# A change to a kernel

A Trainium2 kernel in raw Bass. Each change is traced through the code before it is run; then its result is given, and at the end why.

## The inputs

From the reference program:

~~~python
D_MODEL = 1024
BATCH = 1
SEQ = 256
DEPTH = 1
MLA_HEADS = 8
MLA_Q_RANK = 384
MLA_KV_RANK = 256
MLA_NOPE = 64
MLA_ROPE = 32
MLA_V = 64
ROPE_BASE = 10000.0
DIFF_HEADS = 4
DIFF_D = 64
IN_SPLITS = (MLA_Q_RANK, MLA_KV_RANK, MLA_ROPE,
             2 * DIFF_HEADS * DIFF_D, 2 * DIFF_HEADS * DIFF_D, DIFF_HEADS * 2 * DIFF_D)
IN_WIDTH = sum(IN_SPLITS)
IN_OFFSETS = tuple(int(v) for v in np.cumsum(IN_SPLITS)[:-1])
REL_BUCKETS = 32
REL_MAX_DIST = 128
MEM_LEN = 256
MEM_HEADS = 4
MEM_HEAD_DIM = D_MODEL // MEM_HEADS
D_FF = 2816
Q_BLOCK = 128
ALPHA = (2.0 * DEPTH) ** 0.25
BETA = (8.0 * DEPTH) ** -0.25
LN_EPS = 1e-5
RMS_EPS = 1e-6
DEPTH_2 = 2
HEAD_DIM = 64
N_HEADS = D_MODEL // HEAD_DIM
HEADS_A = (N_HEADS * 3) // 8
HEADS_B = N_HEADS // 4
HEADS_C = N_HEADS - HEADS_A - HEADS_B
D_A = HEADS_A * HEAD_DIM
D_B = HEADS_B * HEAD_DIM
D_C = HEADS_C * HEAD_DIM
D_MIX = D_A + D_B + D_C
D_PROJ = 2 * D_A + 2 * D_B + 3 * D_C
CONV_A_WIDTH = 31
CONV_C_WIDTH = 3
def setup_inputs(seed=0):
    out = dict(first_inputs(seed))
    for name, value in second_inputs(seed + 1).items():
        if name != "x":
            out[name + "_2"] = value
    for name, value in third_inputs(seed + 2).items():
        if name != "x":
            out[name + "_3"] = value
    return out
def setup_inputs(seed=0):
    import zlib
    import numpy as np
    out = dict(_drawn_inputs(seed))
    spreads = {}
    factors = {'q_norm_g': 8.0,
     'kv_norm_g': 8.0,
     'lam_q1': 3.017,
     'lam_k1': 4.56,
     'lam_q2': 2.973,
     'lam_k2': 4.108,
     'diff_norm_g': 3.338,
     'b_gate': 4.084,
     'norm1_g_3': 8.0,
     'q_norm_g_3': 8.0,
     'k_norm_g_3': 8.0,
     'conv_b_3': 8.0,
     'd_skip_3': 200.0,
     'ssd_norm_g_3': 8.0,
     'norm2_g_3': 8.0,
     'w_peer_q_3': 3.755,
     'peer_keys1_3': 3.769,
     'peer_keys2_3': 3.819,
     'peer_u_3': 4.098,
     'peer_v_3': 3.735}
    for name, (base, spread) in spreads.items():
        noise = np.random.default_rng([zlib.crc32(name.encode()), seed]).standard_normal(out[name].shape)
        drawn = base * np.exp(spread * noise) if base else spread * noise
        out[name] = __import__('jax').numpy.asarray(drawn.astype(out[name].dtype))
    for name, factor in factors.items():
        out[name] = (out[name] * factor).astype(out[name].dtype)
    return out
~~~

## The kernel

This version passes the check below. Parts that the changes do not touch are left out, as marked.

~~~python
import math
from contextlib import ExitStack
import numpy as np
import concourse.bass as bass
from concourse import mybir
from concourse.alu_op_type import AluOpType as ALU
F32 = mybir.dt.float32
F32R = mybir.dt.float32r
U32 = mybir.dt.uint32
ACT = mybir.ActivationFunctionType
AX = mybir.AxisListType
P = 128
D = 1024
SEQ = 256
NT = SEQ // P
# ... lines 16 to 18 left out
RING = 4
# ... lines 20 to 37 left out
NKEY = 128
class Stage:
    def __init__(self, kind, slot, tile, cols, ends, split, widths=(), nk=0):
        self.kind, self.slot, self.tile, self.cols, self.split = kind, slot, tile, cols, split
# ... lines 42 to 46 left out
def plan():
    stages = {}
    slot = tile = 0
# ... lines 50 to 52 left out
        slot, tile = slot + len(cols), tile + len(ends)
    def tok(name, nk, widths, split=True):
# ... lines 55 to 61 left out
    def rows(name, nk, split=False):
        add(name, "rows", [SLOT] * nk, [nk, nk], split)
    def feat(name, ntile, split=True):
# ... lines 65 to 101 left out
    cols, order, run_end, count = [], [], [], [0, 0]
# ... lines 103 to 114 left out
STAGES, NSLOT, COLS, ORDER, RUN_END = plan()
# ... lines 116 to 123 left out
K_ID, K_UT, K_IOTA = 0, 128, 256
# ... lines 125 to 139 left out
NA, NB = 24, 12
N0 = NA + NB
def peer_up(f):
    return f if f <= N0 else N0 + 1 + 3 * (f - N0 - 1) if f <= 2 * N0 else 4 * N0 + 1 + 2 * (f - 2 * N0 - 1)
def peer_down(f):
    if f < N0:
        return N0 + 1 + 3 * f + 2
    if f < 2 * N0:
        return N0 + 1 + 3 * (f - N0) + 1
    return 2 * NKEY - 1 if f == NKEY - 1 else 4 * N0 + 1 + 2 * (f - 2 * N0) + 1
# ... lines 150 to 153 left out
        slot, c0 = s.slot, 0
# ... lines 155 to 223 left out
        at = 0
# ... lines 225 to 291 left out
def build(nc, wstream, rows, mixrow, cols, diag, consts, relb, keys, x_tok, xT_in, memT_in, ws, out, tbuf):
    ctx = ExitStack()
    with ctx:
# ... lines 295 to 297 left out
        def S(name):
            if name not in sems:
                sems[name] = ctx.enter_context(nc.semaphore(name))
            return sems[name]
        ring = sb("ring", [P, RING, SLOT])
        res = sb("res", [P, NT, D])
# ... lines 304 to 312 left out
        psum = ctx.enter_context(nc.psum_tensor("psum", [P, 8, HALF], F32))
        ident, ut, iota = kc[:, K_ID:K_ID + P], kc[:, K_UT:K_UT + P], kc[:, K_IOTA:K_IOTA + P]
# ... lines 315 to 336 left out
        def wait_lin(eng, g):
            if g > 0:
                for t in range(NT):
                    eng.wait_ge(S(f"lin_out{t}"), g)
# ... lines 341 to 352 left out
        class Splitter:
# ... lines 354 to 356 left out
            def one(self, o, turn=0):
                eng, s = self.eng, self.slots[o]
                w = COLS[s]
                raw, hi = ring[:, s % RING, 0:w], wpair[:, 0, o % PAIRS, 0:w]
                if self.high:
                    eng.wait_ge(S(f"loaded{s % RING}"), 16 * (s // RING + 1) + 16 * (LOOP // RING) * turn)
                    if o >= PAIRS:
                        eng.wait_ge(S("w_used"), o - PAIRS + 1 + LOOP * turn)
                    eng.copy(hi, raw).then_inc(S("w_hi"), 1)
                else:
                    eng.wait_ge(S("w_hi"), o + 1 + LOOP * turn)
                    eng.tensor_tensor(wpair[:, 1, o % PAIRS, 0:w], raw, hi.bitcast(F32), ALU.subtract)\
                       .then_inc(S("w_lo"), 1)
# ... lines 370 to 401 left out
        class Chain:
            def __init__(self, eng, name):
                self.eng, self.sem, self.n = eng, S(name), 0
            def mark(self, ins):
                ins.then_inc(self.sem, 1)
                self.n += 1
            def wait(self, but=0):
                if self.n > but:
                    self.eng.wait_ge(self.sem, self.n - but)
            def __call__(self, ins):
                self.mark(ins)
                self.wait()
# ... lines 414 to 477 left out
        def pe_feat(pe, name, src, after=None, middle=None, between=lambda i: None, where=None):
# ... lines 479 to 499 left out
        def pe_transpose(pe, name, srcs, ready=None, first=0):
            for i, group in enumerate(srcs, first):
# ... lines 502 to 506 left out
                for j, src in enumerate(group):
                    r = src.shape[-1]
                    mm = pe.transpose(psum[0:r, 6 + q % 2, j * P:(j + 1) * P], src, ident)
# ... lines 510 to 576 left out
        def pe_ffn(pe, name):
# ... lines 578 to 592 left out
            def down(f, i=0):
# ... lines 594 to 598 left out
                for nn in range(2):
                    for t in range(NT):
                        products(pe, bank(s.tile + nn, t), [hpair[:, a, (f0 + f) % 2, tt(t)] for a in (0, 1)],
                                 part(w, slice(nn * HALF, (nn + 1) * HALF)), f == 0, False,
                                 "down_done" if nn + t == 2 else None)
                hold(slot)
            body, head = LOOP // 3, 2
            turns = (n - head - 1) // body
# ... lines 607 to 610 left out
            with pe.Fori(0, turns) as i:
                for f in range(head, head + body):
                    up(f + 1, i)
                    down(f, i)
            for f in range(head + turns * body, n - 1):
                up(f + 1)
# ... lines 617 to 625 stand in the diff
                products(pe, bank(s.tile + nn, t), [hpair[:, a, (h + j) % 2, tt(t)] for a in (0, 1)],
                         part(ws_[j], slice(nn * HALF, (nn + 1) * HALF)), False, j == 1,
                         f"lin_done{t}" if j == 1 else None)
            for slot in slots:
                hold(slot)
        H0 = FT0["peer"]
        D0 = H0 - 2 * (H0 // NF)
        def pe_peer_up(pe, f, i=0, step=0, ks=range(KD)):
            s = STAGES["peer"]
            slot = s.slot + peer_up(f)
            if ks[0] == 0:
                pe.wait_ge(S("hid_act"), H0 + f - 1 + step * i)
# ... lines 638 to 646 left out
        def pe_peer_down(pe, h, f, i=0, step=0):
            s = STAGES["peer"]
            slot = s.slot + peer_down(f)
            w = weights(pe, slot, i)
            pe.wait_ge(S("hid_out"), H0 + h + 1 + step * i)
            for nn in range(2):
                for t in range(NT):
                    products(pe, bank(s.tile + nn, t), [hpair[:, a, h % 2, tt(t)] for a in (0, 1)],
                             part(w, slice(nn * HALF, (nn + 1) * HALF)), h == 0, False,
                             "down_done" if nn + t == 2 else None)
            hold(slot)
        def pe_peer(pe):
            def round3(k, i=0):
                pe_peer_up(pe, N0 + 1 + k, i, 4)
                pe_peer_down(pe, 2 * k, N0 + k, i, 8)
                pe_peer_down(pe, 2 * k + 1, k, i, 8)
            def round2(f, i=0):
                pe_peer_up(pe, f + 1, i, 6)
                pe_peer_down(pe, f, f, i, 6)
            pe_peer_up(pe, N0)
            for k in range(4):
                round3(k)
            with pe.Fori(0, N0 // 4 - 2) as i:
                for k in range(4, 8):
                    round3(k, i)
            for k in range(N0 - 4, N0):
                round3(k)
            with pe.Fori(0, (NKEY - 2 - 2 * N0) // 6) as i:
                for f in range(2 * N0, 2 * N0 + 6):
# ... lines 676 to 682 stand in the diff
            return small[:, 512 + (f % 2) * SEQ:512 + (f % 2 + 1) * SEQ]
        def loop_tiles(eng, split, name, step):
            n, per = NF, 3
            o = ORDER[STAGES[name].slot][1]
            body, head = LOOP // per, 2
            turns = (n - head - 1) // body
            def turn(f, i=0):
                step(f, i)
                if f < n - 1:
                    for k in range(per * (f + 1), per * (f + 2)):
                        split.one(o + k, i)
# ... lines 694 to 696 left out
            with eng.Fori(0, turns) as i:
                for f in range(head, head + body):
                    turn(f, i)
            for f in range(head + turns * body, n):
# ... lines 701 to 731 left out
        def act_peer(act, split):
            o = ORDER[STAGES["peer"].slot][1]
            def gelu(f, read, i=0, step=0):
                act.wait_ge(S("hid_done"), H0 + f + 1 + step * i)
                if read is not None:
                    act.wait_ge(S("hid_out"), read)
                act.activation(gated(f), psum[:, 4 + f % 2, 0:SEQ], ACT.Gelu).then_inc(S("hid_act"), 1)
            def consumed(f):
                return H0 + 2 * (f - 2 - N0) + 1 if f < 2 * N0 + 2 else H0 + f - 1
            def round3(k, i=0, slots=3):
                f = N0 + 1 + k
                gelu(f, consumed(f) + 8 * i if k > 0 else None, i, 4)
                for j in range(slots):
                    split.one(o + N0 + 4 + 3 * k + j, i)
            def round2(f, i=0, slots=2):
                gelu(f + 1, consumed(f + 1) + 6 * i, i, 6)
                for j in range(slots):
                    split.one(o + 4 * N0 + 1 + 2 * (f + 1 - 2 * N0) + j, i)
            gelu(N0, None)
            split.to(o + N0 + 4)
            for k in range(4):
                round3(k)
            with act.Fori(0, N0 // 4 - 2) as i:
                for k in range(4, 8):
                    round3(k, i)
            for k in range(N0 - 4, N0):
                round3(k, 0, 3 if k < N0 - 1 else 2)
            round2(2 * N0)
            turns = (NKEY - 3 - 2 * N0) // 6
# ... lines 761 to 768 stand in the diff
                return H0 + k + 1 + (max(0, k - NA) if k < N0 else NB)
            def weight(f):
                return wexp[:, :, bass.ds(f - NA, 1)].rearrange("p s o -> p (s o)")
            def fresh_tile(k, h, i, wi, hi, step):
                f = N0 + k
                dve.wait_ge(S("hid_act"), H0 + f + 1 + step * i)
# ... lines 775 to 778 left out
                dve_halves(dve, h, whole(h), H0 + h + 1 + hi * i)
            def early_tile(k, i, wi):
# ... lines 781 to 790 left out
                dve_halves(dve, h, src, H0 + h + 1 + 8 * i)
            def round3(k, i=0):
                wi = 4 if k + 1 < NA else 8
                for j in range(2):
                    split.one(o + N0 + 4 + 3 * k + j, i)
                fresh_tile(k + 1, 2 * k + 2, i, wi, 8, 4)
                early_tile(k + 1, i, wi)
                split.one(o + N0 + 6 + 3 * k, i)
            def round2(f, i=0, slots=2):
                fresh_tile(f - N0, f, i, 6, 6, 6)
                for j in range(slots):
                    split.one(o + 4 * N0 + 1 + 2 * (f + 1 - 2 * N0) + j, i)
            split.to(o + N0 + 4)
# ... lines 804 to 813 left out
            for k in range(N0 - 5, N0 - 1):
                round3(k)
            for j in range(2):
                split.one(o + N0 + 4 + 3 * (N0 - 1) + j)
            turns = (NKEY - 2 - 2 * N0) // 6
            with dve.Fori(0, turns) as i:
                for f in range(2 * N0, 2 * N0 + 6):
                    round2(f, i)
            for f in range(2 * N0 + 6 * turns, NKEY):
                round2(f, 0, 2 if f < NKEY - 2 else NKEY - 1 - f)
# ... lines 824 to 837 left out
        def halves(h):
            return slice(h * HALF, (h + 1) * HALF)
        class Rows:
            def __init__(self, dve, chain, stage, scale):
                self.dve, self.chain, self.s, self.scale = dve, chain, STAGES[stage], scale
            def add(self, t, h):
                r = res[:, t, halves(h)]
                self.dve.wait_ge(S(f"lin_done{t}"), self.s.tile + h + 1)
                self.dve.scalar_tensor_tensor(out=r, in0=bank(self.s.tile + h, t), scalar=self.scale, in1=r, op0=ALU.mult,
                                              op1=ALU.add).then_inc(S(f"lin_out{t}"), 1)
            def added(self, t, h=1):
                self.dve.wait_ge(S(f"lin_out{t}"), self.s.tile + h + 1)
            def stats(self, t, h):
                self.added(t, h)
                self.chain.mark(self.dve.bn_stats(bst[:, t, 6 * h:6 * h + 6], res[:, t, halves(h)]))
            def spread(self, t, eps):
                self.chain.wait()
# ... lines 855 to 859 left out
            def rms(self, name, t, h, dst):
                self.dve.scalar_tensor_tensor(out=dst[:, t, halves(h)], in0=res[:, t, halves(h)],
                                              scalar=rstd[:, t:t + 1], in1=row_of(name)[:, halves(h)], op0=ALU.mult,
                                              op1=ALU.mult).then_inc(S("normed"), 1)
            def layer(self, name, t, h):
                r, row = res[:, t, halves(h)], row_of(name)
                self.chain(self.dve.scalar_tensor_tensor(out=r, in0=r, scalar=mv[:, t, 0:1], in1=row[:, halves(h)],
                                                         op0=ALU.subtract, op1=ALU.mult))
                self.dve.scalar_tensor_tensor(out=r, in0=r, scalar=rstd[:, t:t + 1], in1=row[:, D:][:, halves(h)],
# ... lines 869 to 871 left out
            def row_used(self, name):
                self.normed(name, 1)
                self.dve.nop().then_inc(S("row_used"), 1)
        def dve_rms(dve, rows, name, joint):
# ... lines 876 to 880 left out
            rows.added(0)
# ... lines 882 to 885 left out
        def dve_rms_last(dve, rows, name):
            rows.added(1)
# ... lines 888 to 915 left out
        def act_sqrt(act, name):
            i = NORMS.index(name)
            act.activation(spare, eps_col, ACT.Sqrt)
            for t in range(NT):
                one = slice(t, t + 1)
                if name in LAYER:
                    act.wait_ge(S("norm_ms"), 2 * LAYER.index(name) + t + 1)
                    act.activation(sd[:, one], ms[:, one], ACT.Sqrt).then_inc(S("norm_sd"), 1)
                    continue
                for h in range(2):
                    if name in BEFORE:
                        act.wait_ge(S("normed"), 4 * NORMS.index(BEFORE[name]) + 2 * t + h + 1)
                    else:
                        act.wait_ge(S(f"lin_out{t}"), STAGES[SOURCE[name]].tile + h + 1)
                    act.activation(hn[:, t, halves(h)], res[:, t, halves(h)], ACT.Square,
                                   accum_out=ssq[:, t, h:h + 1]).then_inc(S("norm_sq"), 1)
                    act.wait_ge(S("norm_sq"), 4 * RMS.index(name) + 2 * t + h + 1)
                    if h == 0:
                        act.activation(part_ms[:, one], ssq[:, t, 0:1], ACT.Identity, bias=eps_col,
# ... lines 935 to 953 left out
        def conv(eng, chain, pad, acc, tiles, upto, taps, w0, b0=None):
            for k in range(upto):
                for f in tiles:
# ... lines 957 to 962 left out
                    else:
                        chain.wait(len(tiles) - 1)
# ... lines 965 to 981 left out
        def pe_attn(pe, a, piece=lambda i: None):
            n, u = a.units, a.u0
            for i in range(n + 2):
# ... lines 985 to 1001 left out
                if 0 <= j < n:
# ... lines 1003 to 1005 left out
                    for e in range(2):
                        for k in range(a.nk(j)):
                            mm = pe.transpose(psum[:, 6 + j % 2, e * SEQ + k * P:e * SEQ + (k + 1) * P],
                                              pbuf(j)[:, e, k * P:(k + 1) * P], ident)
# ... lines 1010 to 1047 left out
        def dve_attn(dve, chain, a, put, amid=lambda i: None, behind=lambda i: None):
# ... lines 1049 to 1120 left out
        xs = region(0, NT, 2048)
        y3 = region(4096, NT, 2048)
        bT = region(8192, 8, SEQ)
        cT = region(10240, 8, SEQ)
# ... lines 1125 to 1132 stand in the diff
        def zz(t, n, last=19968):
            k = 2 * n + t
            return region(25600 + 512 * k, 512) if k < 6 else region(last + 512 * (k - 6), 512)
        def y_pair(i, a):
# ... lines 1137 to 1143 left out
        sc3 = region(4096, NT, 16, NKEY)
        sc3b = region(8192, NT, 16, NKEY)
# ... lines 1146 to 1164 left out
        wexp = region(0, SEQ, NKEY - NA)
        ga = region(SEQ * (NKEY - NA), NA, SEQ)
# ... lines 1167 to 1183 left out
        def bias_mla(dve, chain, i, sc, to):
            m = mask[:, i % 2, 0:sc.shape[-1]].unsqueeze(1).to_broadcast([P, 2, sc.shape[-1]])
# ... lines 1186 to 1192 left out
        def bias_moba(dve, chain, i, sc, to):
# ... lines 1194 to 1197 left out
            chain.wait()
# ... lines 1199 to 1209 left out
        def _(sp):
            for s in range(RING):
                if s == 3:
                    sp.wait_ge(S("x_in3"), 16)
                sp.dma_start(ring[:, s, :], wstream[s]).then_inc(S(f"loaded{s}"), 16)
            def load(s, i=0):
                split, o = ORDER[s - RING]
                sp.wait_ge(S("w_lo" if split else "raw_used"), o + 1 + RING * i)
                sp.dma_start(ring[:, s % RING, :], wstream[s + RING * i]).then_inc(S(f"loaded{s % RING}"), 16)
            s = RING
            while s < NSLOT:
# ... lines 1221 to 1223 left out
                turns = (end - s) // RING
                if turns > 1:
                    with sp.Fori(0, turns) as i:
                        for p in range(RING):
                            load(s + p, i)
                    s += turns * RING
# ... lines 1230 to 1238 stand in the diff
            split = Splitter(pool)
            pool.memset(relx, NEG).then_inc(S("relx"), 1)
            pool.wait_ge(S("w_lo"), 8)
            pool.dma_start(kc[:, :], consts[:, 0:384]).then_inc(S("c_base"), 16)
            pool.dma_start(res[:, :, :], x_tok.rearrange("b (t p) d -> p (b t) d", p=P)).then_inc(S("x_res"), 16)
# ... lines 1244 to 1249 left out
            pool.dma_start(mixp, mixrow.to_broadcast([P, 1024])).then_inc(S("c_mixp"), 16)
            def load_row(name):
# ... lines 1252 to 1254 left out
                pool.dma_start(par[:, m % 2, :], rows[m:m + 1, :].to_broadcast([P, 2048])).then_inc(S(f"row{m % 2}"), 16)
# ... lines 1256 to 1280 left out
            pool.dma_start(distm, consts[:, K_DIST:K_DIST + 512].rearrange("p (t k) -> p t k", t=2)).then_inc(S("c_dist"), 16)
            load_row("ssdn")
            pool.wait_ge(S("moba_done"), 1)
            pool.dma_start(uto, consts[:, K_UTO:K_UTO + 3 * P]).then_inc(S("c_uto"), 16)
# ... lines 1285 to 1291 stand in the diff
                    pool.wait_ge(S("skip3"), NT * m + t + 1)
                    xm = xs[:, t, m * HALF:(m + 1) * HALF].rearrange("p (h d) -> p h d", d=64)
                    dt = tiny[:, 9, 32 * t + 8 * m:32 * t + 8 * m + 8]
                    pool.tensor_tensor(xm, xm, dt.unsqueeze(2).to_broadcast([P, 8, 64]), ALU.mult)\
# ... lines 1296 to 1298 left out
            split.at = ORDER[STAGES["peer"].slot][1]
            pool.wait_ge(S("w_lo"), split.at)
            split.to(split.at + NA + 2)
            wait_tr(pool, Q["peer"] + 2)
# ... lines 1303 to 1309 left out
        def _(pe):
# ... lines 1311 to 1322 left out
            def ln1_between(i):
                if i == 1:
                    pe.wait_ge(S("trow"), 1)
                if i == 2:
                    pe_norm(pe, "ln1", res)
# ... lines 1328 to 1376 left out
            pe_tok(pe, "memv1", of(memT), between=lambda i: pe_norm(pe, "ln2", res) if i == 2 else None)
# ... lines 1378 to 1385 left out
            pe_norm(pe, "ln3", res)
            x_comes("ln3")
            pe_ffn(pe, "ffn1")
            for l in range(2):
# ... lines 1390 to 1443 left out
                for t in range(NT):
                    for f in range(3):
                        mm = pe.matmul(psum[:, 4 + t, f * P:(f + 1) * P], cacc[:, f, tt(t)], ident, start=False,
# ... lines 1447 to 1473 left out
            def xs_groups(n):
                if 2 <= n <= 5:
                    m = n - 2
                    pe.wait_ge(S("silu3"), m + 1)
                    for i in range(2):
# ... lines 1479 to 1481 left out
                        for j in range(4):
                            mm = pe.transpose(psum[:, 6 + q % 2, j * P:(j + 1) * P],
                                              cvb[:, m % 2, 2 * i + j % 2, tt(j // 2)], ident)
# ... lines 1485 to 1498 left out
            pe.wait_ge(S("segs"), 1)
            pe.wait_ge(S("ssd_consts"), 1)
# ... lines 1501 to 1513 left out
            for i in range(SSD_H + 2):
                if i in (2, 3):
                    gate_piece(i - 2)
                if i < SSD_H:
# ... lines 1518 to 1521 left out
                        pe.matmul(psum[:, 6 + g % 2, 0:256], bT[:, g, 0:P], cT[:, g, :], start=True, stop=True)
                        pe.matmul(psum[:, 6 + g % 2, 256:384], bT[:, g, P:2 * P], cT[:, g, P:2 * P], start=True,
                                  stop=True).then_inc(S("cb_done"), 1)
# ... lines 1525 to 1531 stand in the diff
                h = i - 2
                if h >= 0:
                    g, m = h // 4, ebuf[:, h % 4, :]
# ... lines 1535 to 1548 left out
            def y_group(i):
# ... lines 1550 to 1554 left out
                for j in range(4):
                    c = 2 * i + j // 2
                    mm = pe.transpose(psum[:, 6 + q % 2, j * P:(j + 1) * P], y3[:, j % 2, c * P:(c + 1) * P], ident)
# ... lines 1558 to 1564 left out
            for k in range(16):
# ... lines 1566 to 1571 left out
                for nn in range(2):
                    for t in range(NT):
                        products(pe, bank(s.tile + nn, t), [xpair[:, a, k % 8, tt(t)] for a in (0, 1)],
                                 part(w, halves(nn)), k == 0, False)
# ... lines 1576 to 1579 left out
            for nn in range(2):
                for t in range(NT):
                    for j in range(2):
                        products(pe, bank(s.tile + nn, t), [xpair[:, a, 6 + j, tt(t)] for a in (0, 1)],
                                 part(w[j], halves(nn)), False, j == 1, f"lin_done{t}" if j == 1 else None)
# ... lines 1585 to 1612 left out
            pe_transpose(pe, "peer", [[sel[:, a, t, :] for a in (0, 1) for t in range(NT)],
                                      [sel[:, 2, t, :] for t in range(NT)]])
            wait_lin(pe, STAGES["peer"].tile)
# ... lines 1616 to 1632 left out
        def _(act):
# ... lines 1634 to 1636 left out
            def lin(name, t, put, ns=None):
                s = STAGES[name]
                for n in range(s.ntile) if ns is None else ns:
                    split.cover(name, n)
                    act.wait_ge(S(f"lin_done{t}"), s.tile + n + 1)
                    put(n, bank(s.tile + n, t)).then_inc(S(f"lin_out{t}"), 1)
# ... lines 1643 to 1722 left out
            for l in range(2):
# ... lines 1724 to 1740 left out
                for t in range(NT):
                    act.wait_ge(S(f"lin_done{t}"), s.tile + 1)
                    act.activation(buv[:, t, :], bank(s.tile, t), ACT.Gelu_apprx_tanh).then_inc(S(f"lin_out{t}"), 1)
# ... lines 1744 to 1761 left out
            for n in range(s.ntile):
# ... lines 1763 to 1766 left out
                if n < 4:
                    for t in range(NT):
                        act.wait_ge(S(f"lin_out{t}"), s.tile + n + 1)
                        act.activation(sq3[:, t, c], qkv[:, t, c], ACT.Square).then_inc(S("qk_sq"), 1)
            def gates(name, ns=(0, 1)):
                s = STAGES[name]
                for n in ns:
                    split.cover(name, n)
                    for t in range(NT):
# ... lines 1776 to 1778 left out
                        act.activation(g3[:, t, n * HALF:(n + 1) * HALF], bank(s.tile + n, t),
                                       ACT.Sigmoid).then_inc(S(f"lin_out{t}"), 1)
# ... lines 1781 to 1841 left out
            for t in range(NT):
# ... lines 1843 to 1845 left out
                copy(g3[:, t, 0:HALF], bank(s.tile, t)).then_inc(S(f"lin_out{t}"), 1)
# ... lines 1847 to 1850 left out
            act.wait_ge(S("segs"), 1)
# ... lines 1852 to 1874 left out
            for t in range(NT):
                act.wait_ge(S(f"lin_done{t}"), s.tile + 2)
                act.activation(g3[:, t, HALF:D], bank(s.tile, t), ACT.Sigmoid).then_inc(S(f"lin_out{t}"), 1)
# ... lines 1878 to 1902 left out
            o = ORDER[STAGES["peer"].slot][1]
            def early(f):
                act.wait_ge(S("hid_done"), H0 + f + 1)
# ... lines 1906 to 1915 left out
            tr("peer", 2, lambda i, b: (selT[:, 2 * i:2 * i + 2 - i, :],
# ... lines 1917 to 1926 left out
            wait_tr(act, Q["peer"] + 2)
# ... lines 1928 to 1942 left out
        def _(dve):
# ... lines 1944 to 1946 left out
            def lin(name, t, put, ns=None):
                s = STAGES[name]
                for n in range(s.ntile) if ns is None else ns:
                    split.cover(name, n)
                    dve.wait_ge(S(f"lin_done{t}"), s.tile + n + 1)
# ... lines 1952 to 1960 stand in the diff
                dve.wait_ge(S("x_hi"), i + 1)
                dve.tensor_tensor(xpair[:, 1, 2 * i:2 * i + 2, :], x32[:, 2 * i:2 * i + 2, :],
                                  xpair[:, 0, 2 * i:2 * i + 2, :].bitcast(F32), ALU.subtract).then_inc(S("x0_lo"), 1)
# ... lines 1964 to 1982 left out
            chain.wait()
# ... lines 1984 to 1986 left out
            chain.wait()
# ... lines 1988 to 2001 left out
            chain.wait()
            dve.nop().then_inc(S("c_normed"), 1)
# ... lines 2004 to 2017 left out
            dve.nop().then_inc(S("lam_sum"), 1)
# ... lines 2019 to 2028 left out
            for t in range(NT):
                rope(ckv[:, t, 256:272], ckv[:, t, 272:288], *angles[t], rtmp[:, 0, :], rtmp[:, 8, :])
                chain(copy(km[:, t, :, 64:96], ckv[:, t, 256:288].unsqueeze(1).to_broadcast([P, 8, 32])))
            lin("qb", 1, lambda n, b: copy(qm[:, 1, 4 * n:4 * n + 4, :].rearrange("p h a -> p (h a)"), b[:, 0:384]))
            wait_lin(dve, STAGES["qb"].tile + 2)
            for t in range(NT):
                c8, s8 = (a.unsqueeze(1).to_broadcast([P, 8, 16]) for a in angles[t])
# ... lines 2036 to 2042 left out
            dve.nop().then_inc(S("roped"), 1)
            split.begin("gate", 2)
            wait_row(dve, "bgate")
            def gate_out(n, b):
                g = STAGES["gate"].tile + n
                c = slice(n * HALF, (n + 1) * HALF)
                for t in range(NT):
                    dve.wait_ge(S(f"lin_done{t}"), g + 1)
                    dve.tensor_tensor(gate[:, t, c], b(t), row_of("bgate")[:, c], ALU.add).then_inc(S(f"lin_out{t}"), 1)
                if n % 2 == 1:
                    wait_lin(dve, g + 1)
                    dve.nop().then_inc(S("gate_sum"), 1)
# ... lines 2055 to 2062 left out
            def scaled(j, o, to, dv):
                return dve.tensor_tensor(to, o[:, 0:2 * dv].rearrange("p (e d) -> p e d", e=2),
                                         rsum[:, j % 4, :].unsqueeze(2).to_broadcast([P, 2, dv]), ALU.mult)
# ... lines 2066 to 2081 left out
            chain.wait()
# ... lines 2083 to 2085 left out
            chain.wait()
            chain(dve.tensor_scalar(gst[:, 0:8], gst[:, 0:8], 1.0 / P, RMS_EPS, ALU.mult, ALU.add))
            dve.nop().then_inc(S("od_ms"), 1)
# ... lines 2089 to 2091 left out
            for t in range(NT):
                od = om[:, t, 512:1024].rearrange("p (h d) -> p h d", h=4)
                chain(dve.tensor_tensor(od, od, grs[:, 4 * t:4 * t + 4].unsqueeze(2).to_broadcast([P, 4, P]), ALU.mult))
                chain(dve.scalar_tensor_tensor(out=od, in0=od, scalar=1.0 - LAM_INIT,
                                               in1=mixp[:, 640:768].unsqueeze(1).to_broadcast([P, 4, P]),
                                               op0=ALU.mult, op1=ALU.mult))
            dve.nop().then_inc(S("om_ready"), 1)
            gate_out(3, lambda t: bank(STAGES["gate"].tile + 3, t))
            dve.nop().then_inc(S("row_used"), 1)
# ... lines 2101 to 2103 left out
            for name in ("upm", "upd"):
                s = STAGES[name]
                dve.wait_ge(S("gate_ready"), 1 + (name == "upd"))
                for n in range(2):
                    split.cover(name, n)
                    for t in range(NT):
                        c = slice(n * HALF, (n + 1) * HALF)
                        dve.wait_ge(S(f"lin_done{t}"), s.tile + n + 1)
                        if name == "upm":
                            dve.tensor_tensor(mix[:, t, c], bank(s.tile + n, t), gate[:, t, c], ALU.mult)\
                               .then_inc(S(f"lin_out{t}"), 1)
                        else:
                            g = gate[:, t, D + n * HALF:D + (n + 1) * HALF]
                            dve.tensor_tensor(g, bank(s.tile + n, t), g, ALU.mult).then_inc(S(f"lin_out{t}"), 1)
                            dve.wait_ge(S(f"lin_out{t}"), s.tile + n + 1)
                            chain(dve.tensor_tensor(mix[:, t, c], mix[:, t, c], g, ALU.add))
            dve.nop().then_inc(S("mixed"), 1)
# ... lines 2121 to 2133 left out
            dve.nop().then_inc(S("mo_ready"), 1)
# ... lines 2135 to 2139 left out
            dve.nop().then_inc(S("ws_free"), 1)
# ... lines 2141 to 2168 left out
            for l in range(2):
# ... lines 2170 to 2191 left out
                def layer_stats(src, cols, sig):
                    for t in range(NT):
                        chain.mark(dve.bn_stats(bst[:, t, 0:6], src(t)))
                    chain.wait()
                    for t in range(NT):
                        chain.mark(dve.bn_aggr(mv[:, t, :], bst[:, t, 0:6]))
                    chain.wait()
                    chain(dve.tensor_scalar(gst[:, cols], mv[:, :, 1], LN_EPS, None, ALU.add))
                    dve.nop().then_inc(S(sig), 1)
                def layer_rows(src, out_, g, b, cols, sig):
# ... lines 2202 to 2206 left out
                    chain.wait()
# ... lines 2208 to 2211 left out
                    chain.wait()
# ... lines 2213 to 2226 left out
                dve.nop().then_inc(S("v_normed"), 1)
# ... lines 2228 to 2241 left out
                dve.nop().then_inc(S("c_pad"), 1)
# ... lines 2243 to 2252 left out
                chain.wait()
                dve.nop().then_inc(S(f"tr_out{q % 2}"), 1)
                dve.nop().then_inc(S("b_mixed"), 1)
# ... lines 2256 to 2260 left out
                dve.nop().then_inc(S("c_ready"), 1)
# ... lines 2262 to 2264 left out
                chain.wait()
                dve.nop().then_inc(S("conv_a"), 1)
# ... lines 2267 to 2269 left out
                dve.nop().then_inc(S("row_used"), 1)
                dve.nop().then_inc(S("a_normed"), 1)
                if l == 0:
                    dve.nop().then_inc(S("ws_free"), 1)
# ... lines 2274 to 2284 left out
            rows.added(0)
            rows.rstd("final", 0)
            rows.rms("final", 0, 0, res)
            rows.rms("final", 0, 1, res)
            rows.added(1)
            rows.rstd("final", 1)
            rows.rms("final", 1, 0, res)
            rows.rms("final", 1, 1, res)
# ... lines 2293 to 2300 left out
            dve.nop().then_inc(S("row_used"), 1)
# ... lines 2302 to 2314 left out
            chain.wait()
            chain(dve.tensor_scalar(tiny[:, 0, :], tiny[:, 0, :], 1.0 / 64, RMS_EPS, ALU.mult, ALU.add))
            dve.nop().then_inc(S("qk_ms"), 1)
# ... lines 2318 to 2320 left out
            for b in range(4):
                sc_, c = (0.125, 0) if b < 2 else (1.0, 64)
                heads = [qkv[:, t, b * HALF:(b + 1) * HALF].rearrange("p (h d) -> p h d", d=64) for t in range(NT)]
                for t in range(NT):
                    r0 = 32 * t + 8 * b
                    chain.mark(dve.tensor_tensor(heads[t], heads[t], tiny[:, 2, r0:r0 + 8].unsqueeze(2)
                                                 .to_broadcast([P, 8, 64]), ALU.mult))
                chain.wait()
                for t in range(NT):
                    chain.mark(dve.scalar_tensor_tensor(out=heads[t], in0=heads[t], scalar=sc_,
                                                        in1=hrow[:, c:c + 64].unsqueeze(1).to_broadcast([P, 8, 64]),
# ... lines 2332 to 2334 left out
                chain.wait()
                dve.nop().then_inc(S("qk_normed"), 1)
# ... lines 2337 to 2356 left out
            dve.nop().then_inc(S("moba_done"), 1)
            tr("oa3", 4, into(oaT))
            s = STAGES["atto"]
            for n in range(2):
                for t in range(NT):
                    c = slice(n * HALF, (n + 1) * HALF)
                    dve.wait_ge(S(f"lin_done{t}"), s.tile + n + 1)
                    dve.tensor_tensor(mix3[:, t, c], bank(s.tile + n, t), g3[:, t, c], ALU.mult)\
                       .then_inc(S(f"lin_out{t}"), 1)
# ... lines 2366 to 2369 left out
            for t in range(NT):
                dve.wait_ge(S(f"lin_done{t}"), s.tile + 1)
                dve.tensor_tensor(T(0)[:, 32 * t:32 * t + 32], bank(s.tile, t)[:, 0:32], hrow[:, 128:160], ALU.add)\
                   .then_inc(S(f"lin_out{t}"), 1)
# ... lines 2374 to 2377 left out
            dve.nop().then_inc(S("dt_arg"), 1)
            chain.mark(dve.memset(cbuf[:, 0, :, 0:3], 0.0))
            chain(dve.memset(cbuf[:, 1, :, 0:3], 0.0))
            dve.nop().then_inc(S("pads"), 1)
            dve.wait_ge(S("dt_exp"), 2)
            chain(dve.tensor_scalar(T(4), T(3), 1.0, None, ALU.add))
            dve.nop().then_inc(S("dt_one"), 1)
# ... lines 2385 to 2393 left out
            for t in range(NT):
# ... lines 2395 to 2397 left out
                chain.mark(dve.scalar_tensor_tensor(
                    out=T(2 * t).rearrange("p (a h) -> p a h", a=2), in0=T(9)[:, c].unsqueeze(1).to_broadcast([P, 2, 32]),
                    scalar=-1.0, in1=T(11)[:, 0:32].unsqueeze(1).to_broadcast([P, 2, 32]), op0=ALU.mult, op1=ALU.mult))
            chain.wait()
            dve.nop().then_inc(S("steps"), 1)
            def skip_term(m):
                wait_tr(dve, Q["xs"] + 2 * m + 2)
                c = slice(m * HALF, (m + 1) * HALF)
                for t in range(NT):
                    dve.tensor_tensor(y3[:, t, c].rearrange("p (h d) -> p h d", d=64),
                                      xs[:, t, c].rearrange("p (h d) -> p h d", d=64),
                                      hrow[:, 192 + 8 * m:200 + 8 * m].unsqueeze(2).to_broadcast([P, 8, 64]),
                                      ALU.mult).then_inc(S("skip3"), 1)
            s = STAGES["xbc"]
            for n in range(s.ntile):
# ... lines 2413 to 2422 left out
                for k in range(1, SSD_CONV):
                    for f in range(4):
                        if k == 1:
                            dve.wait_ge(S("tap3"), 4 * n + f + 1)
                        else:
                            chain.wait(3)
# ... lines 2429 to 2431 left out
                        chain.mark(dve.scalar_tensor_tensor(out=acc, in0=src, scalar=w, in1=acc, op0=ALU.mult,
                                                            op1=ALU.add))
                    if k == 2:
                        split.step()
                chain.wait()
# ... lines 2437 to 2446 stand in the diff
            dve.wait_ge(S("c_uto"), 16)
            dve.wait_ge(S("skip3"), 8)
            for i in range(SSD_H + 5):
# ... lines 2450 to 2475 left out
            dve.nop().then_inc(S("y_ms"), 1)
# ... lines 2477 to 2480 left out
            for b in range(4):
                c = slice(b * HALF, (b + 1) * HALF)
                for t in range(NT):
                    yt = y3[:, t, c].rearrange("p (g d) -> p g d", g=2)
                    chain.mark(dve.tensor_tensor(yt, yt, gst[:, 8 * t + 2 * b:8 * t + 2 * b + 2].unsqueeze(2)
                                                 .to_broadcast([P, 2, 256]), ALU.mult))
                chain.wait()
# ... lines 2488 to 2491 left out
                chain.wait()
                dve.nop().then_inc(S("y_normed"), 1)
            dve.nop().then_inc(S("row_used"), 1)
# ... lines 2495 to 2503 left out
            for n in range(2):
                for t in range(NT):
                    c = slice(n * HALF, (n + 1) * HALF)
                    dve.wait_ge(S(f"lin_done{t}"), s.tile + n + 1)
                    dve.tensor_tensor(g3[:, t, c], bank(s.tile + n, t), g3[:, t, c], ALU.mult)\
                       .then_inc(S(f"lin_out{t}"), 1)
                    dve.wait_ge(S(f"lin_out{t}"), s.tile + n + 1)
                    chain(dve.tensor_tensor(mix3[:, t, c], mix3[:, t, c], g3[:, t, c], ALU.add))
                dve.nop().then_inc(S("mix3"), 1)
# ... lines 2513 to 2516 left out
            def top16(units, between=lambda: None):
                for v, ix, a, b in units:
                    chain.mark(dve.max(v[:, 0:8], a))
                chain.wait()
# ... lines 2521 to 2524 left out
                chain.wait()
# ... lines 2526 to 2528 left out
                chain.wait()
# ... lines 2530 to 2532 left out
                chain.wait()
# ... lines 2534 to 2558 left out
            for t in range(NT):
                v = v16[:, t].rearrange("p (h b) k -> p h b k", b=2)
                vp = v16p[:, t].rearrange("p (h b) k -> p h b k", b=2)
                for a0, na, nb, off in ((0, 1, 16, 0), (1, 3, 8, 16), (4, 4, 4, 40), (8, 8, 1, 56)):
                    chain.mark(dve.tensor_tensor(
                        cand[:, t, :, off:off + na * nb].rearrange("p h (a b) -> p h a b", a=na),
                        vp[:, :, 0, a0:a0 + na].unsqueeze(3).to_broadcast([P, 8, na, nb]),
                        v[:, :, 1, 0:nb].unsqueeze(2).to_broadcast([P, 8, na, nb]), ALU.add))
            chain.wait()
# ... lines 2568 to 2573 left out
            for t in range(NT):
                chain.mark(dve.tensor_tensor(candb[:, t, :, 0:16], cv[:, t], cv[:, t, :, 0:1].to_broadcast([P, 8, 16]),
                                             ALU.subtract))
            chain.wait()
            for t in range(NT):
                chain.mark(copy(cv[:, t], candb[:, t, :, 0:16]))
            chain.wait()
            dve.nop().then_inc(S("top_shift"), 1)
# ... lines 2582 to 2595 left out
            for half, rank in enumerate((caf, cbf)):
                for a in range(PEER_K):
                    chain.mark(dve.scalar_tensor_tensor(
                        out=picks[:, a], in0=rank, scalar=float(a),
                        in1=keys_[:, :, :, half, a:a + 1].to_broadcast([P, NT, PEER_H, PEER_K]),
                        op0=ALU.is_equal, op1=ALU.mult))
                chain.wait()
# ... lines 2603 to 2607 left out
            for t in range(NT):
                chain.mark(dve.tensor_tensor(sel[:, 2, t, :].rearrange("p (h k) -> p h k", h=8), cv[:, t],
                                             gsm[:, t, :].unsqueeze(2).to_broadcast([P, 8, 16]), ALU.mult))
            chain.wait()
            dve.nop().then_inc(S("selected"), 1)
            tr("peer", 2, lambda i, b: (selT[:, 2 * i:2 * i + 2 - i, :],
                                        b[:, 0:512 - 256 * i].rearrange("p (c s) -> p c s", s=SEQ)))
            wait_tr(dve, Q["peer"] + 2)
# ... lines 2616 to 2625 left out
            o = ORDER[STAGES["peer"].slot][1]
# ... lines 2627 to 2630 left out
            dve.wait_ge(S("hid_act"), H0 + NA)
# ... lines 2632 to 2639 left out
                    split.to(o + NA + 3 + n // 5)
            dve.wait_ge(S("w_out"), SEQ // 4)
            dve_peer(dve, split)
            rows = Rows(dve, chain, "peer", 1.0)
# ... lines 2644 to 2652 stand in the diff
    x = {k: np.asarray(v) for k, v in inputs.items()}
    arrays = {
        "wstream": pack_stream(x),
        "rows": pack_rows(x),
# ... lines 2657 to 2661 left out
        "keys": np.ascontiguousarray(np.stack([x["peer_keys1_3"][0], x["peer_keys2_3"][0]], axis=1)
                                     .transpose(3, 0, 1, 2).reshape(P, 2 * PEER_H, NKEY)),
# ... lines 2664 to 2676 left out
~~~

## The check

Each version is built for the chip and then run in the instruction-level simulator with its race detector on. The run must end, and the outputs must be finite and agree with the reference within bounds. A version can fail by a data race, a semaphore race, a deadlock, NaN or inf, wrong values, a read of memory that it has not written, or a refusal by the build. The simulator fills memory that was never written with NaN and refuses most reads of bytes that still belong to an earlier tile. The race detector takes semaphore waits and drains, with what follows from them, as order. Queue order serves between TensorE's matmuls and transposes, except in the row-tile case below; on another engine it does not order a compute instruction's write after an earlier compute instruction's read, whatever the distance. It also counts as data races, when nothing orders them, two engines on one PSUM bank and 32-partition quadrant, reads included; two matmuls from different row tiles of one tiling mode into one bank and quadrant; and two Pool instructions in which different Q7 cores both read or both write the same 16 partitions, the cores being counted from each operand's start partition. A wait on an engine's compute instruction covers its earlier compute instructions. Most reads of SBUF or PSUM bytes last written under another tensor's name are refused, padding included.

## Change 1, to the kernel above

~~~diff
--- before.py
+++ after.py
@@ -617,9 +617,11 @@
                 if f < n - 2:
                     down(f)
             pe_last_downs(pe, s, f0 + n - 2, [s.slot + down_slot(n - 2), s.slot + down_slot(n - 1)])
-        def pe_last_downs(pe, s, h, slots):
+        BY_TOKENS = ((0, 0, 0), (0, 1, 0), (0, 0, 1), (0, 1, 1), (1, 0, 0), (1, 0, 1), (1, 1, 0), (1, 1, 1))
+        BY_BLOCK = [(t, nn, j) for j in range(2) for t in range(NT) for nn in range(2)]
+        def pe_last_downs(pe, s, h, slots, order=BY_TOKENS):
             ws_ = []
-            for t, nn, j in ((0, 0, 0), (0, 1, 0), (0, 0, 1), (0, 1, 1), (1, 0, 0), (1, 0, 1), (1, 1, 0), (1, 1, 1)):
+            for t, nn, j in order:
                 if (t, nn) == (0, 0):
                     ws_.append(weights(pe, slots[j]))
                     pe.wait_ge(S("hid_out"), h + j + 1)
@@ -676,7 +678,7 @@
                     round2(f, i)
             pe_peer_up(pe, NKEY - 1)
             s = STAGES["peer"]
-            pe_last_downs(pe, s, H0 + NKEY - 2, [s.slot + peer_down(NKEY - 2), s.slot + peer_down(NKEY - 1)])
+            pe_last_downs(pe, s, H0 + NKEY - 2, [s.slot + peer_down(NKEY - 2), s.slot + peer_down(NKEY - 1)], BY_BLOCK)
         def whole(f):
             return small[:, (f % 2) * SEQ:(f % 2 + 1) * SEQ]
         def gated(f):
@@ -761,8 +763,10 @@
             with act.Fori(0, turns) as i:
                 for f in range(2 * N0 + 1, 2 * N0 + 7):
                     round2(f, i)
-            for f in range(2 * N0 + 1 + 6 * turns, NKEY - 1):
-                round2(f, 0, 2 if f < NKEY - 2 else 1)
+            for f in range(2 * N0 + 1 + 6 * turns, NKEY - 2):
+                round2(f)
+            split.one(o + 2 * NKEY - 1)
+            gelu(NKEY - 1, consumed(NKEY - 1))
         def dve_peer(dve, split):
             o = ORDER[STAGES["peer"].slot][1]
             def whole_count(k):
@@ -1125,8 +1129,8 @@
         cbuf = region(12288, 2, 4, 259)
         cvb = region(14400, 2, 4, SEQ)
         flat_h = hpair[:, :, :, :].rearrange("p a b s -> p (a b s)")
-        segs, after_ut, ident_r, pick_row = (flat_h[0:64, 0:384], flat_h[:, 384:512], flat_h[:, 512:640],
-                                             flat_h[0:64, 640:672])
+        segs, after_ut, ident_r, pick_row = (flat_h[:, 0:384], flat_h[:, 384:512], flat_h[:, 512:640],
+                                             flat_h[:, 640:672])
         ebuf = region(17216, 4, 384)
         tiny = region(18752, 13, 64)
         uto = region(19584, 3 * P)
@@ -1230,9 +1234,12 @@
                 for p in range(s, end):
                     load(p)
                 s = end
-            sp.wait_ge(S("final_ready"), 1)
-            sp.dma_start(out.rearrange("b (t p) d -> p (b t) d", p=P), res[:, :, :]).then_inc(S("stored"), 16)
-            sp.wait_ge(S("stored"), 16)
+            y = out.rearrange("b (t p) d -> p (b t) d", p=P)
+            for t in range(NT):
+                for h in range(2):
+                    sp.wait_ge(S(f"lin_out{t}"), STAGES["peer"].tile + h + 1)
+                    sp.dma_start(y[:, t, halves(h)], res[:, t, halves(h)]).then_inc(S("stored"), 16)
+            sp.wait_ge(S("stored"), 64)
         @block.gpsimd
         def _(pool):
             chain = Chain(pool, "pool_step")
@@ -1285,7 +1292,8 @@
             load_row("norm2")
             pool.tensor_scalar(after_ut, ut, 1.0, -NEG, ALU.subtract, ALU.mult)
             pool.tensor_copy(ident_r, ident)
-            pool.tensor_tensor(pick_row, ident[0:64, 0:32], ident[0:64, 32:64], ALU.add).then_inc(S("ssd_consts"), 1)
+            pool.tensor_copy(segs[64:128, :], ident[64:128, 0:1].to_broadcast([64, 384]))
+            pool.tensor_tensor(pick_row, ident[:, 0:32], ident[:, 32:64], ALU.add).then_inc(S("ssd_consts"), 1)
             pool.wait_ge(S("steps"), 1)
             for m in range(4):
                 for t in range(NT):
@@ -1525,7 +1533,7 @@
                     if i >= 2:
                         pe.wait_ge(S("sexp"), i - 1)
                     b = psum[:, 4 + i % 2, :]
-                    pe.matmul(b[:, 0:384], pick_row[:, i:i + 1].to_broadcast([64, P]), segs, start=True, stop=False)
+                    pe.matmul(b[:, 0:384], pick_row[:, i:i + 1].to_broadcast([P, P]), segs, start=True, stop=False)
                     pe.matmul(b.rearrange("p (c s) -> p c s", s=P)[:, 0:3:2, :], ident_r,
                               after_ut.unsqueeze(1).to_broadcast([P, 2, P]), start=False, stop=True)\
                       .then_inc(S("rowsum"), 1)
@@ -1952,9 +1960,6 @@
                     put(n, bank(s.tile + n, t)).then_inc(S(f"lin_out{t}"), 1)
             def tr(name, n, dst):
                 out_transpose(dve, copy, 1, name, n, dst)
-            def finish():
-                chain.wait()
-                dve.nop().then_inc(S("final_ready"), 1)
             chain(dve.memset(eps_col, RMS_EPS))
             for i in range(4):
                 split.to(min(i, 1))
@@ -2437,10 +2442,10 @@
                 dve.nop().then_inc(S("conv3"), 1)
             dve.wait_ge(S("acum"), 1)
             chain.mark(dve.tensor_scalar(T(12), psum[:, 4, 0:64], -1.0, None, ALU.mult))
-            chain(copy(segs[:, 0:256], psum[0:64, 5, 0:256]))
+            chain(copy(segs[0:64, 0:256], psum[0:64, 5, 0:256]))
             chain(dve.tensor_tensor(segs[32:64, 0:256], psum[32:64, 5, 0:256], segs[32:64, 0:256].bitcast(F32),
                                     ALU.subtract))
-            copy(segs[:, 256:384], segs[:, P:256].bitcast(F32)).then_inc(S("segs"), 1)
+            copy(segs[0:64, 256:384], segs[0:64, P:256].bitcast(F32)).then_inc(S("segs"), 1)
             split.cover("gssd", 0)
             dve.wait_ge(S("z_silu"), 2)
             chain.wait()
@@ -2644,9 +2649,6 @@
             for t in range(NT):
                 for h in range(2):
                     rows.add(t, h)
-            rows.added(0)
-            rows.added(1)
-            finish()
 def kernel(**inputs):
     import concourse.bacc as bacc
     from concourse.bass_utils import run_bass_kernel_spmd
~~~

### Trace

1. The hunks in order.
- `pe_last_downs` gains `order`; `BY_TOKENS` is the old tuple, `BY_BLOCK` is new. Touches `hid_out`, `lin_done{t}`, the banks `bank(s.tile + nn, t)`.
- `pe_peer` passes `BY_BLOCK`.
- `act_peer` tail: the last `split.one` now precedes the last `gelu`. Touches `w_hi`, `w_used`, `hid_done`, `hid_out`, `hid_act`.
- `segs` and `pick_row` grow from partitions 0:64 to 0:128 of `flat_h`, a view of `hpair`.
- SP: one store on `final_ready` becomes four stores on `lin_out{t}`; the `stored` wait goes from 16 to 64.
- Pool: new `tensor_copy` into `segs[64:128, :]`; `pick_row` is written on 128 partitions.
- PE: the `pick_row` matmul contracts over 128 partitions.
- DVE: `finish` is removed.
- DVE: two `segs` copies are sliced to `0:64`.
- DVE: `rows.added(0)`, `rows.added(1)`, `finish()` are removed.

2. `BY_BLOCK` expands to (0,0,0), (0,1,0), (1,0,0), (1,1,0), (0,0,1), (0,1,1), (1,0,1), (1,1,1). `if (t, nn) == (0, 0)` fires at entry 1 (j=0) and entry 5 (j=1), so `ws_[j]` exists before each use and `hid_out >= h + j + 1` precedes each read of `hpair`. `lin_done0` rises at (0,0,1) then (0,1,1), `lin_done1` at (1,0,1) then (1,1,1): nn = 0 before nn = 1, matching `wait_ge(S(f"lin_done{t}"), self.s.tile + h + 1)`. Each bank still gets j=0 then j=1 with start False. The Trainium skill, "TensorE: Matmul & The Clock Gate", states that matmuls start and end in program order. The four sums are the same.

3. ACT tail with NKEY=128, N0=36. `turns = (128 - 3 - 72) // 6 = 8`; the loop covers f = 73..120. The old tail ran 121..126; the new runs `range(121, 126)` = 121..125 with two slots each, the last being o + 145 + 2·54 + {0,1} = o+253, o+254. Old f=126 did `gelu(127)` then slot o + 145 + 2·55 = o+255 = o + 2·NKEY − 1. The same two instructions remain, swapped.

4. Can the swap deadlock? `split.one(o+255)` waits on `w_used >= o + 256 - PAIRS`. `peer_up(127)` = 145 + 2·54 = 253, `peer_down(126)` = 254, `peer_down(127)` = 255, `peer_down(125)` = 252. Only slots 254 and 255 are consumed after `pe_peer_up(pe, 127)`. PAIRS is left out, but `pe_last_downs` held 254 and 255 together until `hold(slot)`, so PAIRS ≥ 2. At PAIRS = 2 the wait needs slot 253 released, which needs `hid_act >= H0 + 126`, supplied by `gelu(125)`, issued earlier. The ring load needs `w_lo` of slot o+251, split by DVE in `round2(124)` after `gelu(124)`. DVE splits o+255 in `round2(126, 0, 1)`, after this ACT copy. Nothing in the chain needs `gelu(127)`, so no cycle forms.

5. The stores. t=0, h=0 waits `lin_out0 >= tile + 1`, raised by `Rows.add`'s `scalar_tensor_tensor(out=r ...).then_inc(S(f"lin_out{t}"), 1)`, the instruction that writes `res[:, 0, halves(0)]`; likewise for the other three, up to `lin_out1 >= tile + 2`. The removed `rows.added(h=1)` waited on the same `tile + 2`, so the counts agree. The four destinations are disjoint. `stored` is waited only at 64, the sum of all four increments, so no partial count can meet it. The removed `chain.wait()` guarded only the nop on `final_ready`, whose one printed waiter is gone too. `halves` is defined at line 838, before the SP block.

6. Values of the widened matmul. `segs[64:128, :]` is copied from `ident[64:128, 0:1]`: column 0 of the identity on rows 64..127 is 0. `pick_row` rows 64..127 are `ident[p, 0:32] + ident[p, 32:64]` = 0. Rows 64..127 add 0·0. Rows 0..63 are written by the DVE copies as before, now sliced to `0:64`. The matmul's two inputs sit in SBUF; partition starts 0 and 64 are quadrant starts. `pool.tensor_copy(ident_r, ident)` already writes `flat_h` from `ident`, so the dtype pair matches. PE waits `segs >= 1` and `ssd_consts >= 1`; the second comes from the `pick_row` instruction, which follows the new copy, and a wait on it covers Pool's earlier compute instructions. The PE read of `segs[64:128]` is therefore of written bytes, under the name `hpair`. DVE (0:64) and Pool (64:128) write disjoint partitions. Earlier PE reads of `hpair` are guarded by waits in left-out lines 1285 to 1289; that point is not decided here.

7. Neighbours of the new Pool instruction. The four consecutive instructions carry no wait between them:
- A: `tensor_scalar(after_ut, ut, ...)`, start partition 0, 128 partitions.
- B: `tensor_copy(ident_r, ident)`, start 0, 128 partitions.
- C (new): `tensor_copy(segs[64:128, :], ident[64:128, 0:1]...)`, both operands start at 64, 64 partitions.
- D: `tensor_tensor(pick_row, ident[:, 0:32], ident[:, 32:64])`, start 0, 128 partitions.
`.then_inc(S("ssd_consts"), 1)` sits on D alone, and the next wait, `pool.wait_ge(S("steps"), 1)`, comes after D.

8. Do different Q7 cores touch the same 16 partitions? The check counts cores from each operand's start partition. In B and D, core k serves partitions 16k..16k+15, so partitions 64..79 go to core 4 and 112..127 to core 7. In C the count starts at 64: partitions 64..79 go to core 0, 80..95 to core 1, 96..111 to core 2, 112..127 to core 3. Reads: B reads `ident[64:80, 0:128]` with core 4; C reads `ident[64:80, 0]` with core 0. Column 0 is in both, so even the bytes coincide. D reads `ident[64:80, 0:32]` with core 4, again column 0. Writes: B writes `flat_h[64:80, 512:640]` with core 4, C writes `flat_h[64:80, 0:384]` with core 0, the same 16 partitions of `hpair`.

9. Does anything order B against C? The Trainium skill, "GPSIMD Engine Reference", warns that consecutive Pool instructions are no barrier between Q7 cores and asks for a wait on the producer's completion semaphore between them. B has no `then_inc`, C has no wait, and the Pool `chain` is not used on these lines. In the old code the third instruction read `ident[0:64, ...]` from start 0, so partition 16k always met core k; C is the first operand here with a shifted start. The pair B, C, and again C, D, meets the stated rule for a data race.

10. The matmul at K=128 now shares the full-array mode with the `ident_r` matmul into bank 4 + i % 2; both start at row 0, so queue order serves there.

11. Weighing. Steps 2 to 6 and 10 close on printed lines; the write-after-read on `hpair` rests on left-out waits and is only a possibility. The Pool pair of steps 8 and 9 is unordered on every schedule and occurs in the SSD set-up, before the peer tail and the stores. The forecast is a data race reported between `tensor_copy(ident_r, ident)` and the new copy into `segs[64:128, :]`.

Verdict before the run: it fails with a data race (chance of passing: 10 in 100).

### Result

The version failed with a data race.

~~~text
RaceCondition: Serialization hazard (Pool instruction with Q7 core 4 reading SBUF partitions 64-79 then Pool instruction with Q7 core 0 reading SBUF partitions 64-79): the earlier instruction is Pool instruction #44 and engine Pool is only synchronized with Pool instructions through #5 when the current instruction issues; two Q7 cores both reading, or both writing, the same 16 SBUF partitions at the same time can corrupt data and hang the Pool engine (seen on trn2 hardware). Make the Pool engine wait for the earlier instruction's completion before it issues the current one.
Earlier instruction:
I-777 :  PL TensorCopy out=[dt.float32r@hpair_set+512:[[1024, 128], [1, 128]]] in=[dt.float32@kc_set:[[384, 128], [1, 128]]] 
Current instruction:
I-778 :  PL TensorCopy out=[dt.float32r@hpair_set+65536:[[1024, 64], [1, 384]]] in=[dt.float32@kc_set+24576:[[384, 64], [0, 384]]] 
~~~

## Trying a fix

Steps 8 and 9 found this fault: instruction #44, `tensor_copy(ident_r, ident)`, reads partitions 64-79 with core 4, the `segs[64:128, :]` copy with core 0, and Pool is synchronized only through #5. Completion waits are needed before and after that copy; `chain` supplies both.

~~~diff
--- before.py
+++ after.py
@@ -1292,6 +1292,6 @@
             load_row("norm2")
             pool.tensor_scalar(after_ut, ut, 1.0, -NEG, ALU.subtract, ALU.mult)
-            pool.tensor_copy(ident_r, ident)
-            pool.tensor_copy(segs[64:128, :], ident[64:128, 0:1].to_broadcast([64, 384]))
+            chain(pool.tensor_copy(ident_r, ident))
+            chain(pool.tensor_copy(segs[64:128, :], ident[64:128, 0:1].to_broadcast([64, 384])))
             pool.tensor_tensor(pick_row, ident[:, 0:32], ident[:, 32:64], ALU.add).then_inc(S("ssd_consts"), 1)
             pool.wait_ge(S("steps"), 1)
~~~

The first wait covers `ident_r` and the earlier `after_ut` instruction; the second separates the shifted copy from `pick_row`. Every neighbouring pair with different cores is then ordered. The waits need only Pool's own completions, so they add no cycle. `pool_step` counts stay right if the left-out lines also go through `chain`, which is likely. What remains is a hidden write-after-read on `hpair` or a fault in the new stores; both look unlikely. Chance of passing: 87 in 100.

The patched version passed the check.

The pass confirms that the two waits remove the race: they cure it. They give up any overlap between `ident_r`, the `segs` fill and `pick_row` on Pool, and keep the whole change. Filling `segs[64:128, :]` on DVE before the copy that raises `segs` is another possible place. The `pool_step` counts held in this run, which was in the simulator, not on a chip.

## Why change 1 failed

The deciding rule comes from the check and the message: two different Q7 cores reading, or writing, the same 16 partitions must be ordered by a wait or an explicit drain, and the cores are counted from each operand's start partition. In the passing kernel these Pool lines all start at partition 0, so each group of 16 partitions always met the same core, without any wait.

The message says such a pair can corrupt data and hang the Pool engine, as seen on trn2. The effect of this kernel on a chip is not run.

The trace in hindsight. Steps 8 and 9 decided it: core 4 against core 0 on partitions 64..79, with no wait between the two copies. One remark in step 6 is false: it puts the waits that guard `hpair` in left-out lines 1285 to 1289, but those lines stand in the diff, and their one printed wait, on `steps`, comes after the Pool writes. The verdict did not rest on it. Step 9 takes the missing order from the skill page; the rule for two reads or two writes is the check's.

Step 4 needed only a lower bound on the left-out `PAIRS`, but the release of its slots rests on the left-out bodies of `weights` and `hold`, so step 11 overstates it when it says that steps 2 to 6 close on printed lines. Step 6 left the order of the `hpair` writes after earlier PE reads undecided. The patched version keeps the Pool write into `segs[64:128, :]`, the swapped ACT tail, `BY_BLOCK`, the four stores and the 128-partition `pick_row` write, and it passed, so the simulator clears them together. None of them was run alone.

To carry over. When a change adds a Pool instruction whose operands start at a partition other than 0, count its Q7 cores from that start and compare with every Pool instruction, adjacent or not, that no completion wait or explicit drain separates from it. If two different cores both read, or both write, the same 16 partitions with no completion wait or explicit drain between, the check reports a race.
